# A change to a kernel

A Trainium2 kernel in Tile. Each change is traced through the code before it is run; then its result is given, and at the end why.

## The reference

~~~python
import numpy as np
def setup_inputs():
    batch, m, k, n = 16, 512, 512, 512
    return {
        "a": np.random.randn(batch, m, k).astype(np.float32),
        "b": np.random.randn(batch, n, k).astype(np.float32),
    }
def reference(a: np.ndarray, b: np.ndarray) -> np.ndarray:
    return np.matmul(a, b.transpose(0, 2, 1)).astype(np.float32)
import numpy as _np_drawn
_drawn = setup_inputs
def setup_inputs():
    _np_drawn.random.seed(41569602)
    return _drawn()
~~~

## The kernel

This version passes the check below.

~~~python
from contextlib import ExitStack
import concourse.bass as bass
import concourse.tile as tile
from concourse import bass_utils, mybir
from concourse._compat import with_exitstack
from concourse.masks import make_identity
@with_exitstack
def kernel_body(
    ctx: ExitStack,
    tc: tile.TileContext,
    a: bass.AP,
    b: bass.AP,
    out: bass.AP,
):
    nc = tc.nc
    P = 128
    batch, M, K = a.shape
    _, N, _ = b.shape
    J = M // P
    KO = K // P
    HP = P // 2
    HK = K // 2
    pairs = batch // 2
    f32 = mybir.dt.float32
    bf16 = mybir.dt.bfloat16
    NL = 7
    NO = 7
    def sbuf(name, shape, dtype):
        return ctx.enter_context(nc.sbuf_tensor(name, shape, dtype))
    def sem(name):
        return tc.alloc_semaphore(name)
    ld = sbuf("ld", [P, NL, 2 * J, K], f32)
    s_ld = [sem(f"s_ld{i}") for i in range(NL)]
    def load(n, engine):
        u, slot = n // 2, n % NL
        src = (a if n % 2 == 0 else b)[2 * u:2 * u + 2].rearrange(
            "e (p j) k -> (e p) j k", j=2 * J
        )
        return engine.dma_start(ld[:, slot], src)
    load(0, nc.scalar)
    with tc.tile_critical(no_gpsimd_drain=True):
        load(1, nc.sync).then_inc(s_ld[1], 16)
        for n in range(2, NL):
            load(n, nc.scalar).then_inc(s_ld[n], 16)
    with tc.tile_critical(no_gpsimd_drain=True):
        ident = sbuf("ident", [P, P], bf16)
        one = sbuf("one", [P, 1], f32)
        ha, wa, hb, wb = (
            sbuf(name, [P, 2 * J, HK], bf16) for name in ("ha", "wa", "hb", "wb")
        )
        ta = sbuf("ta", [P, KO, 2 * J * P], bf16)
        tb = sbuf("tb", [P, KO, 2 * J * P], bf16)
        ob = sbuf("ob", [P, NO, J, N], f32)
        tp = ctx.enter_context(nc.psum_tensor("tp", [P, 4, 2 * J, P], bf16))
        ps = ctx.enter_context(nc.psum_tensor("ps", [P, 4, N], f32))
        s_set = sem("s_set")
        s_st = [sem(f"s_st{i}") for i in range(NO)]
        s_go = sem("s_go")
        s_wa = sem("s_wa")
        s_wb = sem("s_wb")
        s_ca = sem("s_ca")
        s_cb = sem("s_cb")
        s_da = sem("s_da")
        s_ta = sem("s_ta")
        s_tb = sem("s_tb")
        s_ea = sem("s_ea")
        s_eb = sem("s_eb")
        s_mm = sem("s_mm")
        s_pv = sem("s_pv")
        s_out = sem("s_out")
        nc.gpsimd.memset(ident[:], 0.0).then_inc(s_set, 1)
        nc.gpsimd.wait_ge(s_set, 1)
        nc.gpsimd.affine_select(
            out=ident[:], in_=ident[:], compare_op=mybir.AluOpType.not_equal, fill=1.0,
            base=0, pattern=[[-1, P]], channel_multiplier=1,
        ).then_inc(s_set, 1)
        def landed(n):
            return s_st[n % NO], 16 * (n // NO + 1)
        def store(n, lo=0, hi=J):
            return nc.sync.dma_start(
                out[n].rearrange("(p j) n -> p j n", j=J)[:, lo:hi], ob[:, n % NO, lo:hi]
            )
        for n in range(2 * pairs):
            if n == 0:
                nc.gpsimd.nop().then_inc(s_go, 1)
            else:
                nc.gpsimd.wait_ge(s_ld[n % NL], 16 * ((n - 1) // NL + 1)).then_inc(s_go, 1)
        nc.sync.wait_ge(s_ld[0], 16)
        for n in range(batch):
            nc.sync.wait_ge(s_out, n + 1)
            store(n, hi=J if n < batch - 1 else J - 1).then_inc(landed(n)[0], 16)
        def taker(engine):
            return lambda s, n: engine.wait_ge(s, n).then_inc(s, -n)
        dve = nc.vector.engine
        take = taker(nc.vector)
        nc.vector.nop().then_inc(s_eb, 2)
        nc.vector.nop().then_inc(s_da, 1)
        nc.vector.wait_ge(s_set, 2)
        with nc.Fori(0, pairs, engines=[dve]) as u:
            for x, (h, w, s_c, s_w) in enumerate(
                ((ha, wa, s_ca, s_wa), (hb, wb, s_cb, s_wb))
            ):
                src = ld[:, bass.ds((u * 2 + x) % NL, 1)].rearrange("p o j k -> p (o j) k")
                take(s_go, 1)
                if x == 0:
                    take(s_da, 1)
                nc.vector.tensor_copy(out=h[:, :J, :], in_=src[:, :J, :HK])
                nc.vector.tensor_copy(
                    out=h[:, J:, :], in_=src[:, J:, :HK]
                ).then_inc(s_c, 1)
                nc.vector.tensor_copy(out=w[:], in_=src[:, :, HK:]).then_inc(s_w, 1)
            for ko in range(KO):
                if ko == 0:
                    take(s_wa, 1)
                    take(s_da, 1)
                    nc.vector.tensor_copy(out=ha[:], in_=wa[:]).then_inc(s_ca, 1)
                take(s_tb, 1)
                if ko == 1:
                    take(s_wb, 1)
                    nc.vector.tensor_copy(out=hb[:], in_=wb[:]).then_inc(s_cb, 1)
                nc.vector.tensor_copy(
                    out=tb[:, ko, :],
                    in_=tp[:, 2 + ko % 2].rearrange("k j p -> k (j p)"),
                ).then_inc(s_eb, 1)
        act = nc.scalar.engine
        nc.scalar.nop().then_inc(s_ea, 2)
        nc.scalar.copy(out=one[:], in_=nc.const_aps.tensor(1.0, (P, 1), f32))
        for u in range(pairs):
            for ko in range(KO):
                nc.scalar.wait_ge(s_ta, KO * u + ko + 1)
                for e in range(2):
                    c = nc.scalar.copy(
                        out=ta[:, ko, e * J * P:(e + 1) * J * P].rearrange(
                            "k (j p h) -> k j p h", j=J, h=2
                        ),
                        in_=tp[:, ko % 2, :, e * HP:(e + 1) * HP].rearrange(
                            "k (h j) p -> k j p h", h=2
                        ),
                    )
                c.then_inc(s_ea, 1)
            for n in (2 * u + NL, 2 * u + NL + 1):
                if n < 2 * pairs:
                    load(n, nc.scalar).then_inc(s_ld[n % NL], 16)
            for e in range(2):
                n = 2 * u + e
                if n >= NO:
                    nc.scalar.wait_ge(*landed(n - NO))
                for j in range(J):
                    nc.scalar.wait_ge(s_mm, J * n + j + 1)
                    c = nc.scalar.copy(
                        out=ob[:, n % NO, j, :].rearrange("m (p j) -> m p j", j=2 * J),
                        in_=ps[:, j, :].rearrange("m (j p) -> m p j", j=2 * J),
                    )
                    if e == 0:
                        c.then_inc(s_pv, 1)
                    elif j in (0, J - 1):
                        c.then_inc(s_out, 1)
        pe = nc.tensor.engine
        take = taker(nc.tensor)
        with nc.Fori(0, pairs, engines=[pe]):
            with nc.Fori(0, 2, engines=[pe]):
                for x, (h, s_c, s_t, s_e) in enumerate(
                    ((ha, s_ca, s_ta, s_ea), (hb, s_cb, s_tb, s_eb))
                ):
                    take(s_c, 1)
                    for g in range(2):
                        take(s_e, 1)
                        for j in range(2 * J):
                            t = nc.tensor.transpose(
                                tp[:, 2 * x + g, j, :], h[:, j, g * P:(g + 1) * P], ident[:]
                            )
                            if x == 1 and g == 0 and j == 0:
                                t.then_inc(s_da, 1)
                        t.then_inc(s_t, 1)
            for e in range(2):
                for jj in range(0, J, 2):
                    if e == 1:
                        take(s_pv, 2)
                    for kk in range(0, KO, 2):
                        for j in (jj, jj + 1):
                            for ko in (kk, kk + 1):
                                if (e, jj, j) == (0, 0, 0) and ko >= 2:
                                    nc.tensor.wait_ge(s_ea, ko - 1)
                                    nc.tensor.wait_ge(s_eb, ko - 1)
                                t = nc.tensor.matmul(
                                    ps[:, j, :],
                                    ta[:, ko, (e * J + j) * P:(e * J + j + 1) * P],
                                    tb[:, ko, :].rearrange("k (j p) -> k j p", j=2 * J)[
                                        :, :, e * HP:(e + 1) * HP
                                    ],
                                    start=(ko == 0),
                                    stop=(ko == KO - 1),
                                )
                            if kk == KO - 2:
                                t.then_inc(s_mm, 1)
    with tc.tile_critical(sync_engine=act, no_gpsimd_drain=True):
        for n in range(batch - NO, batch):
            nc.scalar.wait_ge(*landed(n))
    waits = nc.cur_bb.bb.instructions[-1]
    last = store(batch - 1, lo=J - 1)
    tc.add_manual_dep(
        last.ins,
        waits.name,
        mybir.DependencyInfo(mybir.DependencyClass.NoSync, mybir.DependencyReason.DATA),
        reason="order of issue",
    )
_INS = ['a', 'b']
_OUTS = [((16, 512, 512), 'float32')]
def kernel(**inputs):
    import numpy as _np
    import concourse.bacc as _bacc
    import concourse.tile as _tile
    from concourse import mybir as _mybir
    from concourse.bass_utils import run_bass_kernel_spmd as _run
    nc = _bacc.Bacc("TRN2", target_bir_lowering=False, num_devices=1)
    arrays, args = {}, []
    for name in _INS:
        a = _np.ascontiguousarray(inputs[name])
        if a.dtype.kind in "iu":
            a = a.astype(_np.int64)
        arrays[f"in_{name}_dram"] = a
        args.append(nc.dram_tensor(f"in_{name}_dram", a.shape, _mybir.dt.from_np(a.dtype), kind="ExternalInput").ap())
    for i, (shape, dtype) in enumerate(_OUTS):
        dt = _mybir.dt.from_np(_np.dtype(dtype))
        args.append(nc.dram_tensor(f"out_{i}_dram", shape, dt, kind="ExternalOutput").ap())
    with _tile.TileContext(nc) as tc:
        kernel_body(tc, *args)
    r = _run(nc, [arrays], core_ids=[0])
    got = tuple(r.results[0][f"out_{i}_dram"] for i in range(len(_OUTS)))
    return got[0]
~~~

## The check

Each version is built for the chip and then run in the instruction-level simulator with its race detector on. The run must end, and the outputs must be finite and agree with the reference within bounds. A version can fail by a data race, a semaphore race, a deadlock, NaN or inf, wrong values, a read of memory that it has not written, or a refusal by the build. The simulator fills memory that was never written with NaN and refuses most reads of bytes that still belong to an earlier tile. Tile gives a tile its slot at its first write; tiles of one tag take their slots in the order in which the code first writes them, while other ready work may be reordered; a deadlock over slots is found when the kernel is built.

## Change 1, to the kernel above

~~~diff
--- before.py
+++ after.py
@@ -25,35 +25,26 @@
     bf16 = mybir.dt.bfloat16
     NL = 7
     NO = 7
+    X = 11
     def sbuf(name, shape, dtype):
         return ctx.enter_context(nc.sbuf_tensor(name, shape, dtype))
     def sem(name):
         return tc.alloc_semaphore(name)
-    ld = sbuf("ld", [P, NL, 2 * J, K], f32)
-    s_ld = [sem(f"s_ld{i}") for i in range(NL)]
-    def load(n, engine):
-        u, slot = n // 2, n % NL
-        src = (a if n % 2 == 0 else b)[2 * u:2 * u + 2].rearrange(
-            "e (p j) k -> (e p) j k", j=2 * J
-        )
-        return engine.dma_start(ld[:, slot], src)
-    load(0, nc.scalar)
-    with tc.tile_critical(no_gpsimd_drain=True):
-        load(1, nc.sync).then_inc(s_ld[1], 16)
-        for n in range(2, NL):
-            load(n, nc.scalar).then_inc(s_ld[n], 16)
     with tc.tile_critical(no_gpsimd_drain=True):
         ident = sbuf("ident", [P, P], bf16)
         one = sbuf("one", [P, 1], f32)
+        ld = sbuf("ld", [P, NL, 2 * J, K], f32)
         ha, wa, hb, wb = (
             sbuf(name, [P, 2 * J, HK], bf16) for name in ("ha", "wa", "hb", "wb")
         )
         ta = sbuf("ta", [P, KO, 2 * J * P], bf16)
         tb = sbuf("tb", [P, KO, 2 * J * P], bf16)
         ob = sbuf("ob", [P, NO, J, N], f32)
+        turn = sbuf("turn", [P, 4, 2, 16], f32)
         tp = ctx.enter_context(nc.psum_tensor("tp", [P, 4, 2 * J, P], bf16))
         ps = ctx.enter_context(nc.psum_tensor("ps", [P, 4, N], f32))
         s_set = sem("s_set")
+        s_ld = [sem(f"s_ld{i}") for i in range(NL)]
         s_st = [sem(f"s_st{i}") for i in range(NO)]
         s_go = sem("s_go")
         s_wa = sem("s_wa")
@@ -68,27 +59,51 @@
         s_mm = sem("s_mm")
         s_pv = sem("s_pv")
         s_out = sem("s_out")
+        s_x = sem("s_x")
+        s_y = sem("s_y")
         nc.gpsimd.memset(ident[:], 0.0).then_inc(s_set, 1)
         nc.gpsimd.wait_ge(s_set, 1)
         nc.gpsimd.affine_select(
             out=ident[:], in_=ident[:], compare_op=mybir.AluOpType.not_equal, fill=1.0,
             base=0, pattern=[[-1, P]], channel_multiplier=1,
         ).then_inc(s_set, 1)
+        def load(n, engine):
+            u, slot = n // 2, n % NL
+            src = (a if n % 2 == 0 else b)[2 * u:2 * u + 2].rearrange(
+                "e (p j) k -> (e p) j k", j=2 * J
+            )
+            engine.dma_start(ld[:, slot], src).then_inc(s_ld[slot], 16)
         def landed(n):
             return s_st[n % NO], 16 * (n // NO + 1)
-        def store(n, lo=0, hi=J):
-            return nc.sync.dma_start(
-                out[n].rearrange("(p j) n -> p j n", j=J)[:, lo:hi], ob[:, n % NO, lo:hi]
+        def store(n, lo=0, hi=J, step=1, part=slice(0, P), engine=nc.sync):
+            rows = slice(lo, hi, step)
+            return engine.dma_start(
+                out[n].rearrange("(p j) n -> p j n", j=J)[part, rows], ob[part, n % NO, rows]
             )
+        load(0, nc.scalar)
+        load(1, nc.sync)
+        for n in range(2, NL):
+            load(n, nc.scalar)
         for n in range(2 * pairs):
-            if n == 0:
-                nc.gpsimd.nop().then_inc(s_go, 1)
-            else:
-                nc.gpsimd.wait_ge(s_ld[n % NL], 16 * ((n - 1) // NL + 1)).then_inc(s_go, 1)
-        nc.sync.wait_ge(s_ld[0], 16)
+            nc.gpsimd.wait_ge(s_ld[n % NL], 16 * (n // NL + 1)).then_inc(s_go, 1)
+        nc.gpsimd.wait_ge(s_out, X + 1)
+        for i in range(4):
+            nc.gpsimd.dma_start(
+                turn[:5, i], a[0, :5, :64].rearrange("p (x k) -> p x k", x=2)[:, :, :16]
+            ).then_inc(s_y, 16)
+            for part in (slice(20 + i, 32, 4), slice(96 + i, P, 4)):
+                store(X, step=J - 1, part=part, engine=nc.gpsimd).then_inc(s_y, 16)
+        nc.sync.wait_ge(s_ld[0], 32)
         for n in range(batch):
             nc.sync.wait_ge(s_out, n + 1)
-            store(n, hi=J if n < batch - 1 else J - 1).then_inc(landed(n)[0], 16)
+            if n != X:
+                store(n, hi=J if n < batch - 1 else J - 1).then_inc(landed(n)[0], 16)
+                continue
+            store(n, lo=1, hi=J - 1).then_inc(landed(n)[0], 16)
+            store(n, step=J - 1, part=slice(32, 96)).then_inc(s_x, 16)
+            for i in range(4):
+                store(n, step=J - 1, part=slice(i, 16, 4)).then_inc(s_x, 16)
+            store(n, step=J - 1, part=slice(16, 20)).then_inc(s_x, 16)
         def taker(engine):
             return lambda s, n: engine.wait_ge(s, n).then_inc(s, -n)
         dve = nc.vector.engine
@@ -140,7 +155,7 @@
                 c.then_inc(s_ea, 1)
             for n in (2 * u + NL, 2 * u + NL + 1):
                 if n < 2 * pairs:
-                    load(n, nc.scalar).then_inc(s_ld[n % NL], 16)
+                    load(n, nc.scalar)
             for e in range(2):
                 n = 2 * u + e
                 if n >= NO:
@@ -194,6 +209,8 @@
                             if kk == KO - 2:
                                 t.then_inc(s_mm, 1)
     with tc.tile_critical(sync_engine=act, no_gpsimd_drain=True):
+        nc.scalar.wait_ge(s_x, 16 * 6)
+        nc.scalar.wait_ge(s_y, 16 * 12)
         for n in range(batch - NO, batch):
             nc.scalar.wait_ge(*landed(n))
     waits = nc.cur_bb.bb.instructions[-1]
~~~

### Trace

1. Hunks in order.
- Adds `X = 11`. Removes the early `ld`, `s_ld`, `load`, the Tile-tracked `load(0)` and the first critical section.
- `ld` is allocated inside the main critical section. New `turn` [128,4,2,16] f32.
- `s_ld` moves inside. New `s_x`, `s_y`.
- `load` increments `s_ld[slot]` itself. `store` gains `step`, `part`, `engine`. Loads 0 to 6 are issued here.
- GpSimd thresholds become `16 * (n // NL + 1)`. After `s_out >= 12` GpSimd issues 4 `turn` loads and 8 partial stores of entry 11 on `s_y`.
- Sync's first threshold goes from 16 to 32. Entry 11 becomes one store on `s_st[4]` and six on `s_x`.
- ScalarE's refill loses its chained `then_inc`.
- The closing section adds `s_x >= 96` and `s_y >= 192`.

2. Waits that go with the removed block. Tile ordered load 0 before the main section, and GpSimd gave the first `s_go` by a `nop`. Is slot 0 now read early? Load 0 does `.then_inc(s_ld[0], 16)`, and n=0 runs `wait_ge(s_ld[0], 16).then_inc(s_go, 1)`. VectorE's `take(s_go, 1)` precedes the first read of `src`. Load 0 writes slot 0 under the name `ld`, and that chain orders it.

3. `s_ld` counts. n=1: slot 1, 16. n=6: slot 6, 16. n=7: slot 0, 32. n=8: slot 1, 32. n=14: slot 0, 48. n=15: slot 1, 48. Slot 0 receives loads 0, 7, 14, so 16, 32, 48. The old formula gave 16 for n=7 because load 0 did not count; the new one is 16 higher for slot 0 only, as required. `load` returns nothing now, and none of its four call sites chains on the result.

4. Can two loads in flight fill one threshold? Load 7 is issued at u=0 after `wait_ge(s_ta, 4)`. That needs four groups of transposes of `ha`, which need `s_ca`, which follows `take(s_go, 1)`, which follows GpSimd seeing `s_ld[0] >= 16`. Load 14 is issued at u=3 (2·3+8) after `s_ta >= 16`. The second half of those transposes needs the `ha` from `wa` copy, which VectorE runs after the take for n=7 (u=3, x=1). Each slot has one load in flight. Sync's `wait_ge(s_ld[0], 32)` is therefore met by load 7 landing and by nothing else.

5. Progress. Sync's 32 needs load 7, issued at u=0 with no dependence on a store. GpSimd reaches `wait_ge(s_out, X + 1)` only after n=15; load 15 is issued at u=4 (2·4+7). All 16 `s_go` increments precede that line, so VectorE is never starved by it. `s_out` rises twice per pair (e=1, j=0 and j=3), so 12 is reached at u=5, e=1, j=3. Nothing before the closing section depends on `s_x` or `s_y`. No cycle forms.

6. Who writes what the new stores read? Entry 11 is u=5, e=1, `ob` slot 11 % 7 = 4. ScalarE writes rows j=0 to 3. The j=0 copy raises `s_out` to 11 and the j=3 copy to 12. The split stores read rows 0 and 3, each written by a copy that carries its own increment. Sync has `wait_ge(s_out, n + 1)` = 12 and GpSimd has the same value. Rows 1 and 2 are read under the same 12, after the j=3 copy on ScalarE's FIFO queue.

7. Is slot 4 overwritten while GpSimd still reads it? Its users are n=4 and n=11; n=18 does not exist. Before writing entry 11, ScalarE runs `wait_ge(*landed(4))`, which is `s_st[4] >= 16`. Store 4 has thus landed before store 11 is issued. The later `landed(11)` = (`s_st[4]`, 32) is 16 from store 4 plus 16 from the middle-row store. The slot has no later writer.

8. Coverage of `out[11]`. `lo=1, hi=3` gives rows {1,2} on all 128 partitions. `slice(0, 4, 3)` gives rows {0,3}. For those rows the partitions are:
- `slice(i, 16, 4)`, i=0..3: {0,4,8,12} to {3,7,11,15}, together 0 to 15.
- `slice(16, 20)`: 16 to 19.
- `slice(20 + i, 32, 4)`: {20,24,28} to {23,27,31}, together 20 to 31.
- `slice(32, 96)`: 32 to 95.
- `slice(96 + i, P, 4)`: 8 each, together 96 to 127.
The sum is 16+4+12+64+32 = 128 with no repeat. Both sides use the same `part` and `rows`, so shapes and mapping agree. The stores from Sync and GpSimd are unordered against each other, and the DRAM rows 4p+j they write are disjoint, so no byte has two writers.

9. Completion counts. `s_x`: 1+4+1 = 6 DMAs, 96. `s_y`: 4·(1+2) = 12 DMAs, 192. The Trainium skill page "DMA: Bandwidth & Descriptors" warns that DMAs in flight on one semaphore can fill each other's intermediate counts. Each of these semaphores has one threshold, the full total, which needs every increment. `s_x` is raised from Sync only and `s_y` from GpSimd only. With `no_gpsimd_drain=True`, the `s_y` line is what holds the closing section until GpSimd's stores land.

10. `turn`. The destination `turn[:5, i]` is [5,2,16]. The source `a[0, :5, :64]` becomes [5,2,32], then [5,2,16]. Both are f32, so no cast. Each i writes its own 128 bytes on partitions 0 to 4. No instruction reads `turn`, so its unwritten bytes are never touched.

11. Legality. All new operands are SBUF or DRAM, and GpSimd may issue plain DMAs. Its neighbours on the queue are semaphore instructions and other DMAs with disjoint destinations. The same page says the descriptor generator takes the partition from dim 0 and forbids partition steps in later dims. Here the step of 4 sits in dim 0, and the later dims (row step 3·512 elements, then 512 contiguous) stay inside slot 4 of the partition. The rule that dim 0 steps exactly one row is stated in "SBUF — State Buffer" for compute engines. On whether the build takes a dim-0 step of 4 for a DMA, the Trainium skill does not say; this stays open, and the printed lines show no breach.

12. Space per partition. `ld` 114688, the four halves 16384, `ta` and `tb` 16384, `ob` 57344, `ident` 256, `one` 4, `turn` 512: 205572 bytes against about 212992 usable. The growth is 512 bytes and about 7 KiB remain. PSUM is untouched.

13. Closing section. The two new lines come before the `landed` loop, so `instructions[-1]` is taken after the same final statement as before. The last store reads slot 15 % 7 = 1, row 3, which Sync's `s_out >= 16` already covers.

14. Weighing. Thresholds, coverage, slot reuse and progress each close on a printed line. The riskiest new access is GpSimd's partition-strided read of `ob` slot 4 and its write to `out[11]`. It is closed by `nc.gpsimd.wait_ge(s_out, X + 1)` before and `nc.scalar.wait_ge(s_y, 16 * 12)` after. The open point is acceptance of the strided partition slices by the build, which would be met first if it were refused; a reported conflict among the interleaved DRAM writes ranks below it. No fault follows from the code, so the version is expected to pass.

Verdict before the run: it passes the check (chance of passing: 76 in 100).

### Result

The version passed the check. It also gave the right result on a Trainium2 chip.

## Why change 1 passed

A near version read memory that it had not written, or went out of bounds:

~~~text
RuntimeError: Attempt to read data for sbuf tensor ld (id: 6) accessed memory that's uninitialized
~~~

From that version to this one (the hunks that bear on the fault; 4 others are left out):

~~~diff
--- before.py
+++ after.py
@@ -26,25 +26,13 @@
     NL = 7
     NO = 7
+    X = 11
     def sbuf(name, shape, dtype):
         return ctx.enter_context(nc.sbuf_tensor(name, shape, dtype))
     def sem(name):
         return tc.alloc_semaphore(name)
-    ld = sbuf("ld", [P, NL, 2 * J, K], f32)
-    ob = sbuf("ob", [P, NO, J, N], f32)
-    s_ld = [sem(f"s_ld{i}") for i in range(NL)]
-    def load(n, engine):
-        u, slot = n // 2, n % NL
-        src = (a if n % 2 == 0 else b)[2 * u:2 * u + 2].rearrange(
-            "e (p j) k -> (e p) j k", j=2 * J
-        )
-        return engine.dma_start(ld[:, slot], src)
-    nc.scalar.dma_start(ob[:, 5:7].rearrange("p a j k -> p (a j) k"), a[0:2].rearrange("e (p j) k -> (e p) j k", j=2*J))
-    with tc.tile_critical(no_gpsimd_drain=True):
-        load(1, nc.sync).then_inc(s_ld[1], 16)
-        for n in range(2, NL):
-            load(n, nc.scalar).then_inc(s_ld[n], 16)
     with tc.tile_critical(no_gpsimd_drain=True):
         ident = sbuf("ident", [P, P], bf16)
         one = sbuf("one", [P, 1], f32)
+        ld = sbuf("ld", [P, NL, 2 * J, K], f32)
         ha, wa, hb, wb = (
             sbuf(name, [P, 2 * J, HK], bf16) for name in ("ha", "wa", "hb", "wb")
@@ -75,19 +68,41 @@
             base=0, pattern=[[-1, P]], channel_multiplier=1,
         ).then_inc(s_set, 1)
+        def load(n, engine):
+            u, slot = n // 2, n % NL
+            src = (a if n % 2 == 0 else b)[2 * u:2 * u + 2].rearrange(
+                "e (p j) k -> (e p) j k", j=2 * J
+            )
+            engine.dma_start(ld[:, slot], src).then_inc(s_ld[slot], 16)
         def landed(n):
             return s_st[n % NO], 16 * (n // NO + 1)
-        def store(n, lo=0, hi=J):
-            return nc.sync.dma_start(
-                out[n].rearrange("(p j) n -> p j n", j=J)[:, lo:hi], ob[:, n % NO, lo:hi]
+        def store(n, lo=0, hi=J, step=1, part=slice(0, P), engine=nc.sync):
+            rows = slice(lo, hi, step)
+            return engine.dma_start(
+                out[n].rearrange("(p j) n -> p j n", j=J)[part, rows], ob[part, n % NO, rows]
             )
+        load(0, nc.scalar)
+        load(1, nc.sync)
+        for n in range(2, NL):
+            load(n, nc.scalar)
         for n in range(2 * pairs):
-            if n == 0:
-                nc.gpsimd.nop().then_inc(s_go, 1)
-            else:
-                nc.gpsimd.wait_ge(s_ld[n % NL], 16 * ((n - 1) // NL + 1)).then_inc(s_go, 1)
-        nc.sync.wait_ge(s_ld[0], 16)
+            nc.gpsimd.wait_ge(s_ld[n % NL], 16 * (n // NL + 1)).then_inc(s_go, 1)
+        nc.gpsimd.wait_ge(s_out, X + 1)
+        for i in range(4):
+            nc.gpsimd.dma_start(
+                turn[:5, i], a[0, :5, :64].rearrange("p (x k) -> p x k", x=2)[:, :, :16]
+            ).then_inc(s_y, 16)
+            for part in (slice(20 + i, 32, 4), slice(96 + i, P, 4)):
+                store(X, step=J - 1, part=part, engine=nc.gpsimd).then_inc(s_y, 16)
+        nc.sync.wait_ge(s_ld[0], 32)
         for n in range(batch):
             nc.sync.wait_ge(s_out, n + 1)
-            store(n, hi=J if n < batch - 1 else J - 1).then_inc(landed(n)[0], 16)
+            if n != X:
+                store(n, hi=J if n < batch - 1 else J - 1).then_inc(landed(n)[0], 16)
+                continue
+            store(n, lo=1, hi=J - 1).then_inc(landed(n)[0], 16)
+            store(n, step=J - 1, part=slice(32, 96)).then_inc(s_x, 16)
+            for i in range(4):
+                store(n, step=J - 1, part=slice(i, 16, 4)).then_inc(s_x, 16)
+            store(n, step=J - 1, part=slice(16, 20)).then_inc(s_x, 16)
         def taker(engine):
             return lambda s, n: engine.wait_ge(s, n).then_inc(s, -n)
~~~

The weakest place is the first read of `ld` slot 0, because the change removes the early `load(0, nc.scalar)` that Tile ordered before the main section. The deciding rule is the check's: every byte that a `tensor_copy` reads must have been written first, under that name.

In the near version `load(0)` is replaced by a DMA of `a[0:2]` into `ob[:, 5:7]`, the other early loads cover n=1 to 6, and `nc.gpsimd.nop().then_inc(s_go, 1)` releases VectorE for n=0 with no wait. At u=0, x=0 `src` is slot 0, which nothing has written; load 7, its first writer, is issued only after `s_ta >= 4`. The message names `ld` as uninitialized but no instruction; the reader is likely the first `tensor_copy` into `ha`. The same `nop` stands in the original passing kernel, where the early `load(0, nc.scalar)` filled slot 0 before the section began.

This version runs `load(0, nc.scalar)` with `.then_inc(s_ld[slot], 16)`, and n=0 does `wait_ge(s_ld[0], 16).then_inc(s_go, 1)`. The Trainium skill's "DMA: Bandwidth & Descriptors" states that the full 16 means all data landed. Slot 0 then counts 16, 32, 48, matching `16 * (n // NL + 1)`.

The split stores of entry 11 cover 16+4+12+64+32 = 128 partitions once each, after `s_out >= 12`, with totals 96 and 192 awaited.

The trace in hindsight. Step 2 decided it: load 0 fills slot 0 and `s_ld[0] >= 16` gates the first `s_go`, exactly what the near version lacks.

Step 3 holds, including "the new one is 16 higher for slot 0 only": for n=1 to 15 the two formulas differ only at slot 0's n=7 (16 to 32) and n=14 (32 to 48); n=0 had no threshold before, only a `nop`, and now has 16. The thresholds it lists are right.

Step 11 left open whether a dim-0 partition step of 4 is accepted for a DMA; the build took it, and the chip run gave the right result. The doubt in step 14 about a reported conflict among interleaved DRAM writes is settled too: none was reported.

To carry over. When a first load moves out of Tile's tracking into a hand-synchronised critical section, check that it still writes the slot the first trip reads, that its completion gates that read, and that every later threshold on the slot's semaphore counts the added 16.
